# A change to a kernel

A Trainium2 kernel in raw Bass. Each change is traced through the code before it is run; then its result is given, and at the end why.

## The inputs

From the reference program:

~~~python
D_MODEL = 1024
BATCH = 1
SEQ = 1024
DEPTH = 1
DEC_BATCH = 8
DEC_SEQ = 8
PAST_LEN = 4096
PAGE_SIZE = 128
MLA_HEADS = 8
NOPE_DIM = 64
ROPE_DIM = 32
V_DIM = 64
Q_LORA = 384
KV_LORA = 256
MLA_WIDTH = MLA_HEADS * V_DIM
MLA_SCALE = (NOPE_DIM + ROPE_DIM) ** -0.5
ROPE_THETA = 10000.0
Q_BLOCK = 128
CONV_DIM = D_MODEL // 2
CONV_WIDTH = 3
MEM_LEN = 256
X_HEADS = 4
X_HEAD_DIM = 128
X_WIDTH = X_HEADS * X_HEAD_DIM
X_SCALE = X_HEAD_DIM ** -0.5
N_BRANCH = 3
NORM_EPS = 1e-6
DEEPNORM_ALPHA = (2 * DEPTH) ** 0.25
DEEPNORM_BETA = (8 * DEPTH) ** -0.25
NEG_INF = -1e30
SPLIT_SIZES = (Q_LORA, KV_LORA, ROPE_DIM, MLA_WIDTH,
               CONV_DIM, CONV_DIM, CONV_DIM, CONV_DIM,
               X_WIDTH, X_WIDTH, N_BRANCH * D_MODEL)
IN_COLS = int(sum(SPLIT_SIZES))
SPLIT_POINTS = tuple(int(v) for v in np.cumsum(SPLIT_SIZES)[:-1])
kernel_name = "hybrid_mla_shortconv_memxattn_step"
~~~

The reference program's inputs, by name, type and shape:

~~~text
x_prompt: float32 [1, 1024, 1024]
x_sample: float32 [8, 8, 1024]
mem_prompt: float32 [1, 256, 1024]
cache_ckv: float32 [1, 320, 128, 256]
cache_kr: float32 [1, 320, 128, 32]
cache_conv: float32 [1, 8, 2, 512]
cache_mem_k: float32 [1, 8, 256, 4, 128]
cache_mem_v: float32 [1, 8, 256, 4, 128]
page_table: int32 [8, 32]
w_in: float32 [1, 1024, 7328]
q_norm_g: float32 [1, 384]
kv_norm_g: float32 [1, 256]
w_uq: float32 [1, 384, 768]
w_uk: float32 [1, 256, 8, 64]
w_uv: float32 [1, 256, 8, 64]
conv_w: float32 [1, 3, 512]
w_mk: float32 [1, 1024, 512]
w_mv: float32 [1, 1024, 512]
w_p_mla: float32 [1, 512, 1024]
w_p_conv: float32 [1, 512, 1024]
w_p_x: float32 [1, 512, 1024]
w_o: float32 [1, 1024, 1024]
ln_g: float32 [1, 1024]
ln_b: float32 [1, 1024]
~~~

## The kernel

This version passes the check below. Parts that the changes do not touch are left out, as marked.

~~~python
from contextlib import ExitStack
import numpy as np
import concourse.bass as bass
from concourse import mybir
F32 = mybir.dt.float32
F32R = mybir.dt.float32r
I32 = mybir.dt.int32
ALU = mybir.AluOpType
ACT = mybir.ActivationFunctionType
AX = mybir.AxisListType.X
P = 128
BANK = 512
# ... lines 13 to 15 left out
SEQ, DECB, DECS, MEM = 1024, 8, 8, 256
CONV_W = 3
NS = DECB * DECS
T = SEQ + NS
NPT = SEQ // P
NT = NPT + 1
PAST, PAGE = 4096, 128
NPAGES = PAST // PAGE
H, NOPE, ROPE, VD = 8, 64, 32, 64
QK = NOPE + ROPE
HALF = ROPE // 2
QL, KVL = 384, 256
QT, CT = QL // P, KVL // P
MLAW, CONVD, XH, XD = H * VD, D // 2, 4, 128
XW = XH * XD
LAT = QL + KVL + ROPE
# ... lines 32 to 35 left out
NEG = -1e30
# ... lines 37 to 47 left out
def rows(i):
    return P if i < NPT else NS
# ... lines 50 to 53 left out
        self.nc, self.at = nc, at
# ... lines 55 to 61 left out
def project_latents(nc, ps, a, k, at):
# ... lines 63 to 72 left out
    k["uq"], k["ukv"] = m("p2_uq", [P, QT, H * QK]), m("p2_kv", [P, 2, CT, H * VD])
# ... lines 74 to 81 left out
    assert w_at + 4 * (2 * QT * H * QK + 4 * CT * H * VD) <= w_at + 8 * KT * LAT
    m = Map(nc, w_at)
    k["uqh"], k["uql"] = m("p2_uqh", [P, QT, H * QK], F32R), m("p2_uql", [P, QT, H * QK], F32R)
    k["kvh"], k["kvl"] = m("p2_kvh", [P, 2, CT, H * VD], F32R), m("p2_kvl", [P, 2, CT, H * VD], F32R)
# ... lines 86 to 91 left out
    krt, krs = m("p2_krt", [P, NT, ROPE]), m("p2_krs", [P, NT, ROPE])
    k["kr"] = m("p2_kr", [P, NT, ROPE])
# ... lines 94 to 96 left out
    with ExitStack() as c:
# ... lines 98 to 112 left out
        def _(sp):
# ... lines 114 to 122 left out
            def x_dma(i):
# ... lines 124 to 126 left out
                sp.dma_start(xs[0:rows(i), i % 2, :], src).then_inc(x_in[i % 2], 16)
# ... lines 128 to 156 left out
        def _(pe):
            pe.wait_ge(consts, 16)
            def turn(i):
                r = rows(i)
# ... lines 161 to 168 left out
            def latents(i):
                r, b = rows(i), 4 + 2 * (i % 2)
                tok = slice(i * P, i * P + r)
# ... lines 172 to 194 left out
            for h in range(XH):
                for n, (t0, tn) in enumerate(PIECES):
# ... lines 197 to 199 left out
                    wc = slice(h * P, (h + 1) * P)
# ... lines 201 to 206 left out
        def _(act):
            def x_hi(i):
                r = rows(i)
# ... lines 210 to 216 left out
            def squares(i):
                r = rows(i)
# ... lines 219 to 256 left out
        def _(dve):
            dve.memset(k["ssq"][NS:P, NT - 1, :], 1.0).then_inc(zeroed, 2)
# ... lines 259 to 262 left out
            def x_lo(i):
                r = rows(i)
                dve.wait_ge(xh_done, i + 1)
                src = ps[:, 2 * (i % 2):2 * (i % 2) + 2, :].rearrange("p b (j w) -> p (b j) w", w=P)
                tok = slice(i * P, i * P + r)
# ... lines 268 to 274 left out
            for i in range(NT):
                r, b = rows(i), 4 + 2 * (i % 2)
# ... lines 277 to 282 left out
            for j, n in ((0, QL), (1, KVL)):
                last = dve.tensor_scalar(ms[:, :, j:j + 1], k["ssq"][:, :, j:j + 1], 1.0 / n, EPS, ALU.mult, ALU.add)
# ... lines 285 to 289 left out
            for i in range(NT):
                r = rows(i)
# ... lines 292 to 306 left out
            for tt, r in ((slice(0, NPT), P), (slice(NPT, NT), NS)):
                dve.tensor_tensor(krt[0:r, tt], raw[0:r, tt], k["cos"][0:r, tt], ALU.mult)
                dve.tensor_tensor(krs[0:r, tt, 0:HALF], raw[0:r, tt, HALF:ROPE], k["sin"][0:r, tt, 0:HALF], ALU.mult)
                dve.tensor_tensor(krs[0:r, tt, HALF:ROPE], raw[0:r, tt, 0:HALF], k["sin"][0:r, tt, HALF:ROPE],
                                  ALU.mult).then_inc(kr_step, 1)
            dve.wait_ge(kr_step, 2)
            dve.tensor_tensor(kr[:, 0:NPT], krt[:, 0:NPT], krs[:, 0:NPT], ALU.add)
            dve.tensor_tensor(kr[0:NS, NPT], krt[0:NS, NPT], krs[0:NS, NPT], ALU.add)
# ... lines 315 to 317 left out
            dve.tensor_copy(k["cn"][:, :], tok[0:NS, NPT, QL:QL + KVL])
        @block.gpsimd
        def _(pool):
            for u in range(NW):
                hi, lo, t = halves(u)
                pool.wait_ge(wh_done, u + 1)
                mine = slice(0, CUT if u < KT else XW)
# ... lines 325 to 331 left out
def make_qkv(nc, ps, a, k, at):
    uqh, uql, kvh, kvl, kr, tok = k["uqh"], k["uql"], k["kvh"], k["kvl"], k["kr"], k["tok"]
    assert at <= k["qkv_at"] - 4 * (2 * QT * H * QK + 4 * CT * H * VD)
    m = Map(nc, k["qkv_at"])
    ch, cl = m("p2_ch", [P, 2, QT + CT, P], F32R), m("p2_cl", [P, 2, QT + CT, P], F32R)
    m = Map(nc, k["qkv_low"])
    t1, t2 = m("p2_t1", [P, H, ROPE]), m("p2_t2", [P, H, ROPE])
    m = Map(nc, k["qkv_at"] + 2 * 4 * 2 * (QT + CT) * P)
# ... lines 340 to 342 left out
    k["split_at"] = k["qkv_at"] + 2 * 4 * 2 * (QT + CT) * P
# ... lines 344 to 346 left out
    with ExitStack() as c:
# ... lines 348 to 355 left out
        def head_ends(n):
            part = HEAD_PARTS[n]
            hi, lo = (qh, ql) if part < 2 else (kh, kl)
            cols = slice((part % 2) * BANK, (part % 2 + 1) * BANK)
            return ps[0:QK, (2, 3, 0, 1)[n], :], hi[:, 0, cols], lo[:, 0, cols]
        @block.sync
        def _(sp):
            sp.dma_start(a["new_ckv_p"][0, 0].rearrange("(t p) c -> p t c", p=P),
                         tok[:, 0:NPT, QL:QL + KVL]).then_inc(out, 16)
            sp.dma_start(a["new_ckv_s"][0].rearrange("b s c -> (b s) c"),
                         tok[0:NS, NPT, QL:QL + KVL]).then_inc(out, 16)
            sp.dma_start(a["new_kr_p"][0, 0].rearrange("(t p) c -> p t c", p=P), kr[:, 0:NPT, :]).then_inc(out, 16)
            sp.dma_start(a["new_kr_s"][0].rearrange("b s c -> (b s) c"), kr[0:NS, NPT, :]).then_inc(out, 16)
            sp.wait_ge(out, 64)
        @block.tensor
        def _(pe):
            def turn(p):
                i = order[p]
                r, s = rows(i), p % 2
# ... lines 375 to 377 left out
                for t in range(QT + CT):
                    at_ = (2 * s, t * P) if t < QT else (2 * s + 1, (t - QT) * P)
                    last = pe.transpose(ps[:, at_[0], at_[1]:at_[1] + r], tok[0:r, i, t * P:(t + 1) * P],
                                        k["ident"][0:r, 0:r])
                if i == NPT:
                    last = pe.transpose(ps[0:ROPE, 2 * s + 1, CT * P:CT * P + r], kr[0:r, i, :], k["ident"][0:r, 0:r])
                last.then_inc(turned, 1)
            def queries(p):
                r, s = rows(order[p]), p % 2
# ... lines 387 to 390 left out
                for half in range(2):
                    cols = slice(half * 4 * QK, (half + 1) * 4 * QK)
# ... lines 393 to 397 left out
            def latent_part(p, j, done, kept):
                if p > 1:
                    pe.wait_ge(kept, p - 1)
                for t in range(CT):
                    for n, (x, w) in enumerate(((ch, kvh), (ch, kvl), (cl, kvh))):
                        last = pe.matmul(ps[:, 6 + j, :], x[:, p % 2, QT + t, :], w[:, j, t, :],
                                         start=(t == 0 and n == 0), stop=(t == CT - 1 and n == 2))
# ... lines 405 to 434 left out
        def _(act):
            def hi(p):
                i = order[p]
                r, s = rows(i), p % 2
# ... lines 439 to 444 left out
                c1 = ps[:, 2 * s + 1, 0:CT * P].rearrange("p (t w) -> p t w", w=P)
                nc.scalar.activation(ch[:, s, 0:QT, 0:r], c0[:, :, 0:r], ACT.Copy)
                last = nc.scalar.activation(ch[:, s, QT:QT + CT, 0:r], c1[:, :, 0:r], ACT.Copy)
                if i == NPT:
                    nc.scalar.activation(k["cnT"][:, :, :], c1[:, :, 0:r], ACT.Copy)
                    last = nc.scalar.activation(k["krT"][:, :], ps[0:ROPE, 2 * s + 1, CT * P:CT * P + r], ACT.Copy)
                last.then_inc(ch_done, 1)
            def keep_q(p):
                i = order[p]
                r = rows(i)
                act.wait_ge(q_done, p + 1)
                for half in range(2):
                    cols = slice(half * 4 * QK, (half + 1) * 4 * QK)
# ... lines 458 to 489 left out
        def _(dve):
            def lo(p):
                r, s = rows(order[p]), p % 2
# ... lines 493 to 498 left out
                c1 = ps[:, 2 * s + 1, 0:CT * P].rearrange("p (t w) -> p t w", w=P)
                dve.tensor_tensor(cl[:, s, 0:QT, 0:r], c0[:, :, 0:r], f32(ch[:, s, 0:QT, 0:r]), ALU.subtract)
                last = dve.tensor_tensor(cl[:, s, QT:QT + CT, 0:r], c1[:, :, 0:r], f32(ch[:, s, QT:QT + CT, 0:r]),
                                         ALU.subtract)
                last.then_inc(cl_done, 1)
            def rope(p):
                i = order[p]
                r = rows(i)
# ... lines 507 to 509 left out
                qr = (k["q"][:, i, :] if i < NPT else k["q_s"][:, :]).rearrange("p (h n) -> p h n", n=QK)[:, :, NOPE:QK]
                cos = k["cos"][0:r, i, :].unsqueeze(1).broadcast_to([r, H, ROPE])
                sin = k["sin"][0:r, i, :].unsqueeze(1).broadcast_to([r, H, ROPE])
                dve.tensor_tensor(t1[0:r], qr, cos, ALU.mult)
                dve.tensor_tensor(t2[0:r, :, 0:HALF], qr[:, :, HALF:ROPE], sin[:, :, 0:HALF], ALU.mult)
                dve.tensor_tensor(t2[0:r, :, HALF:ROPE], qr[:, :, 0:HALF], sin[:, :, HALF:ROPE], ALU.mult).then_inc(q_rope, 1)
                dve.wait_ge(q_rope, 2 * p + 1)
                dve.tensor_tensor(qr, t1[0:r], t2[0:r], ALU.add).then_inc(q_rope, 1)
            def key_rope(i):
                dve.tensor_copy(k["k"][:, i, :, NOPE:QK], kr[:, i, :].unsqueeze(1).broadcast_to([P, H, ROPE])
# ... lines 520 to 537 left out
def prompt_attention(nc, ps, a, k, at):
# ... lines 539 to 543 left out
    PR, PT, LAG = 8, 4, 3
# ... lines 545 to 576 left out
        both = [(2 * m, 0), (2 * m, 1), (2 * m + 1, 0), (2 * m + 1, 1)]
        return both if m < j else [both[0], both[1], both[3]]
    with ExitStack() as c:
# ... lines 580 to 582 left out
        scored, maxed, exped, recd, normed = sem("scored"), sem("maxed"), sem("exped"), sem("recd"), sem("normed")
# ... lines 584 to 591 left out
        def turn_ends(item):
            _, n, part = item
            hi, lo = (qh, ql) if part < 2 else (kh, kl)
            cols = slice((part % 2) * BANK, (part % 2 + 1) * BANK)
# ... lines 596 to 606 left out
        def _(pe):
# ... lines 608 to 627 left out
            def scores(n):
                h, i = units[n]
                s, b = h % 2, 2 * (n % 2)
                if h and n % NPT == 0:
                    pe.wait_ge(lo_done, 4 * h - 1)
                elif h and n % NPT == 2:
                    pe.wait_ge(lo_done, 4 * h)
                if n >= 2:
                    pe.wait_ge(exped, n - 1)
                q = slice(i * P, (i + 1) * P)
                for ck in range(i // 4 + 1):
                    k0, kn = ck * BANK, min(BANK, (i + 1) * P - ck * BANK)
                    diag = ck == i // 4
                    for j, (x, w) in enumerate(((qh, kh), (qh, kl), (ql, kh))):
                        last = pe.matmul(ps[:, b + ck, 0:kn], x[:, s, q], w[:, s, k0:k0 + kn],
                                         start=(j == 0), stop=(j == 2 and not diag))
                    if diag:
                        last = pe.matmul(ps[:, b + ck, kn - P:kn], id_r[:, :], caus_r[:, :], start=False, stop=True)
                last.then_inc(scored, 1)
# ... lines 647 to 660 left out
            for g in range(NB + LAG):
                if g < NB:
                    scores(2 * g)
                if not pairs(g - LAG):
                    scores(2 * g + 1)
                    for item in turns(g):
                        turn(item)
                for x, pair in enumerate(pairs(g - LAG)):
                    for item in pair:
                        turn_probs(item)
                    if x == 0 and g < NB:
                        scores(2 * g + 1)
# ... lines 673 to 681 left out
        def _(act):
            def high(item):
                act.wait_ge(turned, place[item] + 1)
                if item[1] >= 2:
                    act.wait_ge(scored, (item[1] - 1) * NPT)
# ... lines 687 to 725 left out
        def _(dve):
# ... lines 727 to 737 left out
            def row_max(n):
                w, b = (units[n][1] + 1) * P, 2 * (n % 2)
                dve.wait_ge(scored, n + 1)
# ... lines 741 to 749 left out
            def join(g):
# ... lines 751 to 756 left out
                dve.tensor_tensor(out[:, q0:QB], ps[0:VD, 6 + g % 2, q0:QB], low[:, g % 2, q0:QB],
                                  ALU.add).then_inc(y_done, 1)
# ... lines 759 to 783 left out
G = NPAGES // 4
NG = DECB * G
LAG, NAT, RAWR, PRE = G + 2, G + 11, 8, 16
def decode_space(nc, k, at):
    e = {}
    m = Map(nc, at)
    e["qlat"], e["qrope"] = m("p5_qlat", [P, CT, H, NS]), m("p5_qrope", [P, H, NS])
    e["mask"] = m("p5_mask", [H * DECS, DECB, NS])
    e["pages"], e["rows"] = m("p5_pages", [P, DECB * NPAGES], I32), m("p5_rows", [P, NG], I32)
    e["row_in"] = m("p5_row_in", [P, 1])
    e["raw_r"] = m("p5_rawr", [P, RAWR, 4 * ROPE])
    e["end"] = k["top"] + 4 * QT * H * QK - 16 * NAT * KVL
    assert m.at <= e["end"]
    m = Map(nc, e["end"])
    e["raw_c"] = m("p5_rawc", [P, NAT, 4, KVL])
    e["raw_in"] = [k["sem"](f"p5_raw_in{j}") for j in range(NAT)]
    e["raw_r_in"] = [k["sem"](f"p5_raw_r_in{j}") for j in range(RAWR)]
    return e
def load_pages(sp, a, e, regs, n):
    s = n % NAT
# ... lines 804 to 809 left out
def gather_rotary(nc, a, e, n):
    rows_in = a["cache_kr"].rearrange("o n (p a) c -> (o n p) (a c)", a=4)
    nc.gpsimd.indirect_dma_start(e["raw_r"][:, n % RAWR, :], None, rows_in,
                                 bass.IndirectOffsetOnAxis(e["rows"][:, n:n + 1], 0),
                                 bounds_check=32 * a["cache_ckv"].shape[1] - 1).then_inc(e["raw_r_in"][n % RAWR], 16)
def cross_prompt(nc, ps, a, k, at, e):
# ... lines 816 to 821 left out
    kT = m("p4_kT", [P, XH, MEM])
    PR = 4
    pr, pt = m("p4_pr", [P, PR, MEM]), m("p4_pt", [P, 2, MT, BANK])
    wukT, qsT = m("p5_wukT", [NOPE, H, KVL]), m("p5_qsT", [NOPE, H, NS])
# ... lines 826 to 829 left out
    with ExitStack() as c:
# ... lines 831 to 836 left out
        k_turned, kt_done = sem("k_turned"), sem("kt_done")
        scored, maxed, exped, recd = sem("scored"), sem("maxed"), sem("exped"), sem("recd")
# ... lines 839 to 842 left out
        def _(sp):
# ... lines 844 to 847 left out
            sp.dma_start(e["mask"][:, :, :], a["new_mask"]).then_inc(got, 16)
# ... lines 849 to 858 left out
        def _(pe):
# ... lines 860 to 864 left out
            for h in range(H):
                last = pe.transpose(ps[0:QK, 4, h * NS:(h + 1) * NS], k["q_s"][:, h * QK:(h + 1) * QK],
                                    k["ident"][0:NS, 0:NS])
            last.then_inc(q_turned, 1)
            for t in range(CT):
# ... lines 870 to 873 left out
            for kind in range(2):
                if kind:
                    pe.wait_ge(q_kept, 1)
                    pe.wait_ge(uk_kept, 1)
                    for t in range(CT):
                        for h in range(H):
                            last = pe.matmul(ps[:, 7 - 3 * t, h * NS:(h + 1) * NS], wukT[:, h, t * P:(t + 1) * P],
# ... lines 881 to 895 left out
            pe.wait_ge(kt_done, 1)
            pe.wait_ge(kv_kept, 4)
            def scores(n):
                i, h = units[n]
                if n >= 3:
                    pe.wait_ge(exped, n - 2)
                pe.matmul(ps[:, n % 3, 0:MEM], k["qx"][:, h, i * P:(i + 1) * P], kT[:, h, :],
                          start=True, stop=True).then_inc(scored, 1)
# ... lines 904 to 921 left out
            for n in range(NU + 5):
                if n < NU:
                    scores(n)
# ... lines 925 to 960 left out
        def _(dve):
            dve.wait_ge(q_turned, 1)
            q = ps[:, 4, :].rearrange("p (h w) -> p h w", w=NS)
            dve.tensor_copy(qsT[:, :, :], q[0:NOPE])
            for j in range(4):
                last = dve.tensor_copy(qrope[j * ROPE:(j + 1) * ROPE, :, :], q[NOPE:QK])
            last.then_inc(q_kept, 1)
            dve.wait_ge(uk_turned, 1)
            for z in range(2):
                for t in range(CT):
# ... lines 971 to 974 left out
            for j in range(4):
                part = slice(32 * j, 32 * (j + 1))
                last = dve.tensor_scalar(e["rows"][part, :], e["pages"][part, :].rearrange("p (n z) -> p n z", z=4)[:, :, j],
                                         32.0, e["row_in"][part, :], ALU.mult, ALU.add)
            last.then_inc(rows_done, 1)
            for kind in range(2):
                if kind:
                    dve.wait_ge(lat_done, 1)
                    for t in range(CT):
# ... lines 984 to 989 left out
            dve.tensor_copy(kT[:, :, :].rearrange("p h w -> p (h w)"),
                            ps[:, 4:6, :].rearrange("p b w -> p (b w)")).then_inc(kt_done, 1)
            for n in range(NU + 1):
                if n < NU:
                    dve.wait_ge(scored, n + 1)
# ... lines 995 to 1018 left out
def late_space(nc, k, e):
# ... lines 1020 to 1026 left out
    def x_free(part, t):
        lo = x_at + 4 * T * (part * KT + t) - e["end"]
        slots = range(lo // (16 * KVL), min((lo + 4 * T - 1) // (16 * KVL), NAT - 1) + 1)
        return max(max(n for n in range(NG) if n % NAT == s) for s in slots) + 1
    late["x_free"] = x_free
    return late
def decode_attention(nc, ps, a, k, at, e, late):
    m = Map(nc, at)
    STEPS = range(0, NG + LAG + 2, 2)
    side_of = {n: j + 1 for j, n in enumerate(n for n in STEPS if n + 2 < NG or (n - LAG) % G == 0)}
    R = H * DECS
    HK = BANK // 2
    raw_c, raw_r, raw_in, raw_r_in = e["raw_c"], e["raw_r"], e["raw_in"], e["raw_r_in"]
    qlat, qrope, mask, wuv = e["qlat"], e["qrope"], e["mask"], k["ukv"][:, 1]
    kT, rT = m("p5_kT", [P, 8, BANK]), m("p5_rT", [P, 4, P])
    sc, zero = m("p5_sc", [P, NAT, HK]), m("p5_zero", [P, HK])
    sn = m("p5_sn", [R, 2, NS])
    pt = m("p5_pt", [P, 2, 2, P])
    ptn = m("p5_ptn", [NS, 2, R])
    qc, qr = m("p5_qc", [P, 2, CT, R]), m("p5_qr", [P, 2, 4, R])
    gmax, nmax, mh = m("p5_gmax", [P, 2, G + 2]), m("p5_nmax", [P, 2]), m("p5_mh", [P, 2])
    tots, tot, rec = m("p5_tots", [P, 2, G + 1]), m("p5_tot", [P, 2]), m("p5_rec", [R, 2])
    tlow, tsum = m("p5_tlow", [R, 2]), m("p5_tsum", [R, 2])
    olow, osum = m("p5_olow", [R, KVL]), m("p5_osum", [R, KVL])
    oT = m("p5_oT", [P, CT, H, NS])
    assert m.at <= k["kv_at"]
    with ExitStack() as c:
        sem = lambda n: k["sem"]("p5_" + n)
        turned, kt_done = sem("turned"), sem("kt_done")
        r_turned, rt_done = sem("r_turned"), sem("rt_done")
        q_ready, cleared = sem("q_ready"), sem("cleared")
        scored, s_done = sem("scored"), sem("s_done")
        upper, shifted, low_max, maxed, exped = (sem("upper"), sem("shifted"), sem("low_max"), sem("maxed"),
                                                 sem("exped"))
        tot_done, tot_shift, tot_sum, recd = sem("tot_done"), sem("tot_shift"), sem("tot_sum"), sem("recd")
        p_turned, pt_done = sem("p_turned"), sem("pt_done")
        pv_done, olow_done, osum_done = sem("pv_done"), sem("olow_done"), sem("osum_done")
        o_normed, y_done = sem("o_normed"), sem("y_done")
        block = c.enter_context(nc.Block())
        item = lambda b, g: b * (G + 1) + g
        @block.sync
        def _(sp):
            regs = [sp.alloc_register(f"page{j}") for j in range(4)]
            for n in range(PRE, NG):
                if n >= NAT:
                    sp.wait_ge(pv_done, n - NAT + 1)
                load_pages(sp, a, e, regs, n)
                b = n - (NG - 2 * G)
                if 0 <= b < KV_EARLY:
                    load_mem(sp, a, late["kv"][:, b], b, k["kv_early"][b])
            for part, t in X_EARLY:
                sp.wait_ge(pv_done, late["x_free"](part, t))
                load_x(sp, k, late, part, t)
        @block.tensor
        def _(pe):
            def turn(n):
                s = n % NAT
                pe.wait_ge(raw_in[s], 64 * (n // NAT + 1))
                for t in range(CT):
                    u = CT * n + t
                    if u >= 3:
                        pe.wait_ge(kt_done, u - 2)
                    for j in range(4):
                        last = pe.transpose(ps[:, u % 3, j * P:(j + 1) * P], raw_c[:, s, j, t * P:(t + 1) * P],
                                            k["ident"][:, :])
                    last.then_inc(turned, 1)
            def turn_side(n):
                p = n - LAG
                if n in side_of:
                    pe.wait_ge(rt_done, side_of[n])
                for x in (n + 2, n + 3):
                    if x < NG:
                        pe.wait_ge(raw_r_in[x % RAWR], 16 * (x // RAWR + 1))
                        last = pe.transpose(ps[:, 3, x % 2 * P:(x % 2 + 1) * P], raw_r[:, x % RAWR, :], k["ident"][:, :])
                if 0 <= p < NG and p % G == 0:
                    pe.wait_ge(exped, p // G * (G + 1) + 1)
                    last = pe.transpose(ps[0:NS, 3, 2 * P:2 * P + R], sn[:, p // G % 2, :], k["ident"][0:R, 0:R])
                if p >= G and p % G == 0:
                    pe.wait_ge(o_normed, p // G)
                    for t in range(CT):
# ... lines 1107 to 1116 stand in the diff
                for t in range(CT):
# ... lines 1118 to 1133 stand in the diff
                        pe.matmul(o, qc[:, q, t, :], k["cnT"][:, t, :], start=(t == 0), stop=False)
                    pe.matmul(o, qr[0:ROPE, q, 0, :], k["krT"][:, :], start=False, stop=True).then_inc(scored, 1)
            def turn_probs(p):
                pe.wait_ge(exped, p // G * (G + 1) + 3 + p % G)
                if p:
                    pe.wait_ge(pt_done, p // 2)
                for w in range(4):
                    last = pe.transpose(ps[:, 6, w * P:(w + 1) * P], sc[:, (p + w // 2) % NAT, w % 2 * P:(w % 2 + 1) * P],
                                        k["ident"][:, :])
                last.then_inc(p_turned, 1)
            def values(n):
                b, g = n // G, n % G
                pe.wait_ge(pt_done, n // 2 + 1)
                if g == 0:
                    if b:
                        pe.wait_ge(osum_done, b)
                    pe.matmul(ps[0:R, 7, 0:KVL], ptn[:, b % 2, :], k["cn"][:, :], start=True, stop=False)
                for f in range(2):
                    for e in range(2):
                        last = pe.matmul(ps[e * R:(e + 1) * R, 7, 0:KVL], pt[:, n % 2, f, e * R:(e + 1) * R],
                                         raw_c[:, n % NAT, 2 * e + f, :], start=(g == 0 and f == 0 and e == 1),
                                         stop=(g == G - 1 and f == 1))
                last.then_inc(pv_done, 1)
            turn(0)
            turn(1)
            turn_side(-2)
            for n in STEPS:
                p = n - LAG
                for x in (n + 2, n + 3):
                    if x < NG:
                        turn(x)
                if n in side_of:
# ... lines 1166 to 1174 stand in the diff
            pe.wait_ge(rt_done, len(side_of) + 1)
            for h in range(H):
                for t in range(CT):
                    last = pe.matmul(ps[0:VD, 0, h * NS:(h + 1) * NS], wuv[:, t, h * VD:(h + 1) * VD], oT[:, t, h, :],
                                     start=(t == 0), stop=(t == CT - 1))
            last.then_inc(y_done, 1)
        @block.scalar
        def _(act):
            def copies(n):
                for t in range(CT):
                    u = CT * n + t
                    act.wait_ge(turned, u + 1)
                    if n >= 4:
                        act.wait_ge(scored, item((n - 4) // G, (n - 4) % G) + 1)
                    nc.scalar.activation(kT[:, u % 8, :], ps[:, u % 3, :], ACT.Copy).then_inc(kt_done, 1)
            def exps(b, g):
                act.wait_ge(maxed, b + 1)
                if g == -1 and b >= 2:
                    act.wait_ge(tot_done, b - 1)
                r = R if g < 0 else P
                x = sn[:, b % 2, :] if g < 0 else sc[:, (b * G + g) % NAT, :]
                nc.scalar.activation(x, x, ACT.Exp, bias=nmax[0:r, b % 2:b % 2 + 1],
                                     accum_out=tots[0:r, b % 2, g + 1:g + 2]).then_inc(exped, 1)
            copies(0)
            copies(1)
            for n in STEPS:
                b, g = n // G, n % G
                for x in (n + 2, n + 3):
                    if x < NG:
                        copies(x)
                if G <= n < NG + G:
                    if g == 0:
                        exps(b - 1, -1)
                    exps(b - 1, g)
                    exps(b - 1, g + 1)
                p = n - LAG + 1
                if 0 <= p < NG and p % G == G - 1:
                    s = p // G
                    act.wait_ge(pv_done, (s + 1) * G)
                    if s:
                        act.wait_ge(osum_done, s)
                    nc.scalar.activation(olow[:, :], ps[R:2 * R, 7, 0:KVL], ACT.Copy).then_inc(olow_done, 1)
        @block.vector
        def _(dve):
            def queries(b):
                s = b % 2
                if b >= 2:
                    dve.wait_ge(scored, item(b - 2, G) + 1)
                tok = slice(b * DECS, (b + 1) * DECS)
                for t in range(CT):
                    dve.tensor_copy(qc[:, s, t, :].rearrange("p (h w) -> p h w", w=DECS), qlat[:, t, :, tok])
                for j in range(4):
                    part = slice(j * ROPE, (j + 1) * ROPE)
                    last = dve.tensor_copy(qr[part, s, j, :].rearrange("p (h w) -> p h w", w=DECS), qrope[part, :, tok])
                last.then_inc(q_ready, 1)
            def side(n):
                p = n - LAG
                dve.wait_ge(r_turned, side_of.get(n, 0) + 1)
                if n + 2 < NG:
                    if n >= 2:
                        dve.wait_ge(scored, item((n - 1) // G, (n - 1) % G) + 1)
                    x = (n + 2) % 4
                    last = dve.tensor_copy(rT[:, x:x + 2, :].rearrange("p g w -> p (g w)"), ps[:, 3, 0:2 * P])
                if 0 <= p < NG and p % G == 0:
                    last = dve.tensor_copy(ptn[:, p // G % 2, :], ps[0:NS, 3, 2 * P:2 * P + R])
                if p >= G and p % G == 0:
                    b = p // G - 1
                    src = ps[:, 3, 5 * R:(5 + CT) * R].rearrange("p (t h w) -> p t h w", h=H, w=DECS)
                    for t in range(CT):
                        last = dve.tensor_copy(oT[:, t, :, b * DECS:(b + 1) * DECS], src[:, t])
                last.then_inc(rt_done, 1)
            def keep_scores(n):
                b, g = n // G, n % G
                it = item(b, g)
                dve.wait_ge(scored, it + 1)
                if n >= NAT:
                    dve.wait_ge(p_turned, (n - NAT) // 2 + 1)
                if g == 0 and b >= 2:
                    dve.wait_ge(maxed, b - 1)
                dve.tensor_tensor_reduce(sc[:, n % NAT, :], ps[:, 4 + it % 2, 0:HK], zero[:, :], 1.0, -3e38,
                                         ALU.add, ALU.max, gmax[:, b % 2, g:g + 1]).then_inc(s_done, 1)
                if g == G - 1:
                    it += 1
                    s = b % 2
                    dve.wait_ge(s_done, it)
                    if b >= 2:
                        dve.wait_ge(shifted, b - 1)
                    dve.tensor_reduce(mh[R:P, s:s + 1], gmax[R:P, s, 0:G], AX, ALU.max).then_inc(upper, 1)
                    dve.wait_ge(scored, it + 1)
                    if b >= 2:
                        dve.wait_ge(p_turned, (b - 2) * G // 2 + 1)
                    dve.tensor_tensor_reduce(sn[:, s, :], ps[0:R, 4 + it % 2, 0:NS], mask[:, b, :], 1.0, -3e38,
                                             ALU.add, ALU.max, gmax[0:R, s, G:G + 1]).then_inc(s_done, 1)
                    dve.wait_ge(upper, b + 1)
                    if b >= 2:
                        dve.wait_ge(low_max, b - 1)
                    dve.tensor_copy(gmax[0:R, s, G + 1:G + 2], mh[R:P, s:s + 1]).then_inc(shifted, 1)
                    dve.wait_ge(shifted, b + 1)
                    dve.wait_ge(s_done, it + 1)
                    if b >= 2:
                        dve.wait_ge(exped, (b - 1) * (G + 1))
                    dve.tensor_reduce(nmax[0:R, s:s + 1], gmax[0:R, s, :], AX, ALU.max, negate=True).then_inc(low_max, 1)
                    dve.wait_ge(low_max, b + 1)
                    dve.tensor_copy(nmax[R:P, s:s + 1], nmax[0:R, s:s + 1]).then_inc(maxed, 1)
            def probs(p):
                dve.wait_ge(p_turned, p // 2 + 1)
                if p:
                    dve.wait_ge(pv_done, p)
                dve.tensor_copy(pt[:, :, :, :].rearrange("p g f w -> p (g f w)"), ps[:, 6, :]).then_inc(pt_done, 1)
            def total(b):
                s = b % 2
                dve.wait_ge(exped, (b + 1) * (G + 1))
                if b >= 2:
                    dve.wait_ge(tot_shift, b - 1)
                    dve.wait_ge(o_normed, b - 1)
                dve.tensor_reduce(tot[:, s:s + 1], tots[:, s, :], AX, ALU.add).then_inc(tot_done, 1)
                dve.wait_ge(tot_done, b + 1)
                dve.tensor_copy(tlow[:, s:s + 1], tot[R:P, s:s + 1]).then_inc(tot_shift, 1)
                dve.wait_ge(tot_shift, b + 1)
                dve.tensor_tensor(tsum[:, s:s + 1], tot[0:R, s:s + 1], tlow[:, s:s + 1], ALU.add).then_inc(tot_sum, 1)
                dve.wait_ge(tot_sum, b + 1)
                dve.reciprocal(rec[:, s:s + 1], tsum[:, s:s + 1]).then_inc(recd, 1)
            def finish(b):
                dve.wait_ge(olow_done, b + 1)
                if b:
                    dve.wait_ge(rt_done, side_of[b * G + LAG] + 1)
                dve.tensor_tensor(osum[:, :], ps[0:R, 7, 0:KVL], olow[:, :], ALU.add).then_inc(osum_done, 1)
                dve.wait_ge(osum_done, b + 1)
                dve.wait_ge(recd, b + 1)
                dve.tensor_scalar(osum[:, :], osum[:, :], rec[:, b % 2:b % 2 + 1], None, ALU.mult).then_inc(o_normed, 1)
            dve.memset(zero[:, :], 0.0)
            dve.memset(qr[:, :, :, :], 0.0)
            dve.memset(tots[:, :, :], 0.0).then_inc(cleared, 1)
            dve.wait_ge(cleared, 1)
            queries(0)
            side(-2)
            for n in STEPS:
                b, g = n // G, n % G
                p = n - LAG
                if n in side_of:
                    side(n)
                if 0 <= p < NG:
                    probs(p)
                    if p % G == 4:
                        total(p // G)
                for x in (n, n + 1):
                    if x < NG:
                        keep_scores(x)
                if g == 4 and b + 1 < DECB:
                    queries(b + 1)
                if 0 <= p < NG and p % G == G - 2:
                    finish(p // G)
            dve.wait_ge(y_done, 1)
            src = ps[0:VD, 0, :].rearrange("p (j z w) -> p j z w", z=2, w=NS)
            for z in range(2):
                dve.tensor_copy(k["y_mla"][z * VD:(z + 1) * VD, :, SEQ:T], src[:, :, z, :])
        @block.gpsimd
        def _(pool):
            for n in range(RAWR, NG):
                pool.wait_ge(r_turned, (n - RAWR) // 2 + 1)
                gather_rotary(nc, a, e, n)
def merge_jobs():
    jobs = []
    for br, z0 in ((1, C_ZC), (2, C_ZX), (0, C_ZM)):
        for j in range(4):
            if br == 1:
                jobs += [("c", br, j, C_C + j * P), ("h", br, j, C_H + j * P), ("b", br, j, C_B + j * P)]
            jobs.append(("z", br, j, z0 + j * P))
        gates = [("gate", br, d, C_G + br * D + d * P) for d in range(KT)]
        projs = [("proj", br, d, d * P) for d in range(KT)]
        jobs += gates + projs if br == 0 else [job for pair in zip(gates, projs) for job in pair]
    return jobs
UK, RAW, HL, ST, EARLY = 4, 4, 6, 8, 4
def merge_units(jobs):
    return [(j, u) for j, job in enumerate(jobs) for u in range(1 if job[0] == "proj" else 2)]
# ... lines 1350 to 1376 left out
def cross_decode(nc, ps, a, k, at, e):
# ... lines 1378 to 1383 left out
    R = P // XH
    kv_late = m("p6_kv", [P, DECB - KV_EARLY, 2, MT, XW])
    kT = m("p6_kT", [P, 2, XH, MEM])
    q = m("p6_q", [P, DECB, XH, R])
# ... lines 1388 to 1396 left out
    with ExitStack() as c:
# ... lines 1398 to 1400 left out
        k_turned, kt_low, kt_high, scored, maxed, exped, recd = (
            sem("k_turned"), sem("kt_low"), sem("kt_high"), sem("scored"), sem("maxed"), sem("exped"), sem("recd"))
# ... lines 1403 to 1427 left out
        def _(pe):
# ... lines 1429 to 1438 left out
            def scores(b):
                pe.wait_ge(kt_low, b + 1)
                pe.wait_ge(kt_high, b + 1)
                if b == 0:
                    pe.wait_ge(q_done, XH)
                if b:
                    pe.wait_ge(exped, b)
                for h in range(XH):
                    last = pe.matmul(ps[h * R:(h + 1) * R, 4, 0:MEM], q[:, b, h, :], kT[:, b % 2, h, :], start=True,
                                     stop=True, tile_position=(0, h * R))
                last.then_inc(scored, 1)
# ... lines 1450 to 1456 left out
            def values(b):
# ... lines 1458 to 1460 left out
                for j in range(MT):
                    for h in range(XH):
                        last = pe.matmul(ps[h * R:(h + 1) * R, 6, 0:XD], pt[:, b % 2, j, h * R:(h + 1) * R],
                                         kv(b)[:, 1, j, h * XD:(h + 1) * XD], start=(j == 0), stop=(j == MT - 1),
                                         tile_position=(0, h * R))
# ... lines 1466 to 1478 left out
            for r in range(DECB + 4):
                in_step(((r, turn), (r - 1, scores), (r - 2, turn_probs), (r - 3, values), (r - 4, turn_out)))
# ... lines 1481 to 1483 left out
        def _(act):
            def keys(b):
                act.wait_ge(k_turned, b + 1)
                if b >= 2:
                    act.wait_ge(scored, b - 1)
                nc.scalar.activation(kT[:, b % 2, 2:4, :].rearrange("p h w -> p (h w)"), ps[:, 2 * (b % 2) + 1, :],
# ... lines 1490 to 1509 left out
        def _(dve):
# ... lines 1511 to 1515 left out
            def keys(b):
                dve.wait_ge(k_turned, b + 1)
                if b >= 2:
                    dve.wait_ge(scored, b - 1)
                dve.tensor_copy(kT[:, b % 2, 0:2, :].rearrange("p h w -> p (h w)"), ps[:, 2 * (b % 2), :]
                                ).then_inc(kt_low, 1)
            def maxima(b):
                dve.wait_ge(scored, b + 1)
# ... lines 1524 to 1539 left out
            def keep_y(b):
                dve.wait_ge(o_turned, b + 1)
                src = ps[:, 7, 0:P].rearrange("p (h w) -> p h w", w=R)
# ... lines 1543 to 1554 left out
def merge(nc, ps, a, k, e):
# ... lines 1556 to 1586 left out
    with ExitStack() as c:
# ... lines 1588 to 1602 left out
        def wo_part(w):
            return slice(w // 2 * P, (w // 2 + 1) * P), slice(w % 2 * BANK, (w % 2 + 1) * BANK)
        @block.sync
        def _(sp):
# ... lines 1607 to 1616 left out
            def r_dma(i):
                if i >= 2:
                    sp.wait_ge(h_done, i - 1)
                sp.dma_start(xr[0:rows(i), i % 2, :], x_src(i, "x_prompt", "x_sample")).then_inc(r_in[i % 2], 16)
# ... lines 1621 to 1625 left out
            for i in range(NT):
                if i + 2 < NT:
                    r_dma(i + 2)
                for cut in range(1 if i < NT - 1 else 2):
                    cols = slice(0, D) if i < NT - 1 else slice(cut * BANK, (cut + 1) * BANK)
                    sp.wait_ge(ready, i + cut + 1)
                    sp.dma_start(x_src(i, "y_p", "y_s")[:, cols], hb[0:rows(i), i % 2, cols]).then_inc(out[i % 2], 16)
# ... lines 1633 to 1636 left out
        def _(pe):
# ... lines 1638 to 1655 left out
            for i in range(NT):
                r = rows(i)
# ... lines 1658 to 1688 left out
        def _(act):
# ... lines 1690 to 1719 left out
            for i in range(NT):
                r = rows(i)
# ... lines 1722 to 1738 left out
        def _(dve):
# ... lines 1740 to 1758 left out
            for g, (n, i) in enumerate(pieces):
# ... lines 1760 to 1762 left out
                if g >= TAIL:
# ... lines 1764 to 1774 left out
                    dve.tensor_tensor(z, z, mt[:, j, t0:t0 + tn], ALU.add).then_inc(zed, 1)
# ... lines 1776 to 1787 left out
                if kind == "h":
# ... lines 1789 to 1804 left out
                    for w in range(CONV_W):
# ... lines 1806 to 1808 left out
                        for x, y in ((pp[:, w:w + SEQ], co[:, 0:SEQ]), (pd[:, :, w:w + DECS], cd)):
                            if w:
                                last = dve.scalar_tensor_tensor(out=y, in0=x, scalar=tap, in1=y, op0=ALU.mult, op1=ALU.add)
# ... lines 1812 to 1844 left out
                elif kind == "proj":
# ... lines 1846 to 1852 left out
                    else:
# ... lines 1854 to 1857 left out
                        dve.tensor_tensor(dst, dst, x, ALU.add).then_inc(summed, 1)
# ... lines 1859 to 1865 left out
            for i in range(NT):
                r, s = rows(i), i % 2
# ... lines 1868 to 1872 left out
                if i < NT - 1:
                    dve.wait_ge(o_done, i + 1)
                    src = ps[0:r, 2 * s:2 * s + 2, :].rearrange("p b w -> p (b w)")
                    dve.scalar_tensor_tensor(out=h, in0=xr[0:r, s, :], scalar=ALPHA, in1=src, op0=ALU.mult,
                                             op1=ALU.add).then_inc(h_done, 1)
# ... lines 1878 to 1880 left out
                else:
                    for half in range(2):
                        cols = slice(half * BANK, (half + 1) * BANK)
                        dve.wait_ge(o_done, i + 1 + half)
                        dve.scalar_tensor_tensor(out=h[:, cols], in0=xr[0:r, s, cols], scalar=ALPHA,
                                                 in1=ps[0:r, 2 * s + half, :], op0=ALU.mult, op1=ALU.add).then_inc(h_done, 1)
# ... lines 1887 to 1892 left out
                dve.tensor_scalar(one(ve), mv[0:r, s, 1:2], EPS, None, ALU.add).then_inc(eps_in, 1)
# ... lines 1894 to 1897 left out
                for cut in range(n_cut):
                    cols = slice(cut * D // n_cut, (cut + 1) * D // n_cut)
# ... lines 1900 to 1904 left out
                    dve.scalar_tensor_tensor(out=h[:, cols], in0=h[:, cols], scalar=one(rs), in1=b_b[0:r, cols],
                                             op0=ALU.mult, op1=ALU.add).then_inc(ready, 1)
def hybrid_step(nc, a):
    with ExitStack() as c:
        ps = c.enter_context(nc.psum_tensor("ps", [P, 8, BANK], F32))
# ... lines 1910 to 1924 left out
        k |= {"ssq": keep("ssq", [P, NT, 2]), "q_s": keep("q_s", [NS, H * QK]), "qx_s": keep("qx_s", [P, XH, NS])}
# ... lines 1926 to 1932 left out
        k["top"] = TOP - 4 * (QT * H * QK + 2 * CT * H * VD)
        attn = Map(nc, keep.at)
        k["cos"], k["sin"] = attn("cos", [P, NT, ROPE]), attn("sin", [P, NT, ROPE])
        k["cnT"], k["krT"], k["cn"] = attn("cnT", [P, CT, NS]), attn("krT", [ROPE, NS]), attn("cn", [NS, KVL])
# ... lines 1937 to 1959 left out
def tables():
    pos = np.zeros((NT, P), np.float32)
    pos[:NPT] = np.arange(SEQ, dtype=np.float32).reshape(NPT, P)
    pos[NPT, :NS] = np.tile(PAST + np.arange(DECS, dtype=np.float32), DECB)
    freq = np.float32(10000.0) ** (-np.arange(HALF, dtype=np.float32) * np.float32(2.0 / ROPE))
# ... lines 1965 to 1970 left out
    new = np.full((H, DECS, DECB, DECB, DECS), NEG)
    for b in range(DECB):
        for s in range(DECS):
            new[:, s, b, b, :s + 1] = 0.0
    new = new.reshape(H * DECS, DECB, NS)
    row_in = (np.arange(P) % 32)[:, None]
    return {"ident": np.eye(P), "cos": cos, "sin": sin, "causal": causal, "new_mask": new,
# ... lines 1978 to 1981 left out
_OUTS = [("y_p", (1, SEQ, D)), ("y_s", (DECB, DECS, D)), ("new_ckv_p", (1, 1, SEQ, KVL)),
         ("new_kr_p", (1, 1, SEQ, ROPE)), ("new_conv_p", (1, 1, 2, CONVD)), ("new_mem_k", (1, 1, MEM, XH, XD)),
         ("new_mem_v", (1, 1, MEM, XH, XD)), ("new_ckv_s", (1, DECB, DECS, KVL)),
         ("new_kr_s", (1, DECB, DECS, ROPE)), ("new_conv_s", (1, DECB, 2, CONVD))]
# ... lines 1986 to 1999 left out
~~~

## The check

Each version is built for the chip and then run in the instruction-level simulator with its race detector on. The run must end, and the outputs must be finite and agree with the reference within bounds. A version can fail by a data race, a semaphore race, a deadlock, NaN or inf, wrong values, a read of memory that it has not written, or a refusal by the build. The simulator fills memory that was never written with NaN and refuses most reads of bytes that still belong to an earlier tile.

## Change 1, to the kernel above

~~~diff
--- before.py
+++ after.py
@@ -1107,10 +1107,9 @@
                         w = slice((5 + t) * R, (6 + t) * R)
                         last = pe.transpose(ps[:, 3, w], osum[:, t * P:(t + 1) * P], k["ident"][0:R, 0:R])
                 last.then_inc(r_turned, 1)
-            def scores(n):
+            def latent_scores(n):
                 b, g = n // G, n % G
                 it, q = item(b, g), b % 2
-                bank = 4 + it % 2
                 pe.wait_ge(q_ready, b + 1)
                 if it >= 2:
                     pe.wait_ge(s_done, it - 1)
@@ -1118,16 +1117,26 @@
                     u = CT * n + t
                     pe.wait_ge(kt_done, u + 1)
                     for e in range(2):
-                        pe.matmul(ps[e * R:(e + 1) * R, bank, 0:HK], qc[:, q, t, :], kT[:, u % 8, e * HK:(e + 1) * HK],
-                                  start=(t == 0), stop=False)
+                        pe.matmul(ps[e * R:(e + 1) * R, 4 + it % 2, 0:HK], qc[:, q, t, :],
+                                  kT[:, u % 8, e * HK:(e + 1) * HK], start=(t == 0), stop=False)
+            def rotary_scores(n, j):
+                b, g = n // G, n % G
+                rows, (e, f) = slice(j * ROPE, (j + 1) * ROPE), divmod(j, 2)
+                return pe.matmul(ps[e * R:(e + 1) * R, 4 + item(b, g) % 2, f * P:(f + 1) * P], qr[rows, b % 2, j, :],
+                                 rT[rows, n % 4, :], start=False, stop=(f == 1), tile_position=(j * ROPE, e * R))
+            def scores(n):
+                b = n // G
+                latent_scores(n)
+                latent_scores(n + 1)
                 pe.wait_ge(rt_done, n // 2 + 1)
-                for f in range(2):
-                    for e in range(2):
-                        last = pe.matmul(ps[e * R:(e + 1) * R, bank, f * P:(f + 1) * P], qr[:, q, 2 * e + f, :],
-                                         rT[:, n % 4, :], start=False, stop=(f == 1))
-                last.then_inc(scored, 1)
-                if g == G - 1:
-                    it += 1
+                for x, j in ((n, 0), (n, 2), (n + 1, 1), (n + 1, 3)):
+                    rotary_scores(x, j)
+                rotary_scores(n, 1)
+                rotary_scores(n, 3).then_inc(scored, 1)
+                rotary_scores(n + 1, 0)
+                rotary_scores(n + 1, 2).then_inc(scored, 1)
+                if (n + 1) % G == G - 1:
+                    it, q = item(b, G), b % 2
                     pe.wait_ge(s_done, it - 1)
                     o = ps[0:R, 4 + it % 2, 0:NS]
                     for t in range(CT):
@@ -1166,9 +1175,8 @@
                     turn_side(n)
                 if 0 <= p < NG:
                     turn_probs(p)
-                for x in (n, n + 1):
-                    if x < NG:
-                        scores(x)
+                if n < NG:
+                    scores(n)
                 for x in (p, p + 1):
                     if 0 <= x < NG:
                         values(x)
~~~

### Trace

1. The diff, hunk by hunk.
- Hunk 1: `scores(n)` is renamed `latent_scores(n)` and the local `bank` is dropped; the waits on `q_ready` and `s_done` stay inside it.
- Hunk 2: the latent matmuls name `4 + it % 2` directly. New `rotary_scores(n, j)` issues a 32-row matmul from `qr[rows, b % 2, j, :]` and `rT[rows, n % 4, :]` into `ps[e*R:(e+1)*R, 4 + item % 2, f*P:(f+1)*P]` with `tile_position=(j * ROPE, e * R)`. New `scores(n)` handles n and n+1 together: both latent parts, one `rt_done` wait, eight rotary matmuls, two `scored` increments, then the new-token block under `(n + 1) % G == G - 1`. It touches banks 4 and 5, `kT`, `qc`, `qr`, `rT`.
- Hunk 3: the loop over `(n, n + 1)` becomes `if n < NG: scores(n)`.

2. Constants. G = 8, NG = 64, R = 64, HK = 256, CT = 2, `item(b, g) = 9b + g`. n is even, so n and n+1 share b and receive items of opposite parity. n=0: items 0, 1, banks 4, 5. n=8: items 9, 10, banks 5, 4. n=62: items 69, 70, banks 5, 4. `n < NG` with even n covers 0..63, the same set as before.

3. Removed and moved waits. The old `rt_done >= n // 2 + 1` had the same value for n and n+1, so one wait covers both `rT` slots. The counts of `scored` are unchanged: n gives it+1, n+1 gives it+2, the new-token block gives one more. For n=6, `item(0, 8)` = 8 equals the old `it += 1` from 7, and `q = b % 2` is the same. The name `rows` inside `rotary_scores` is local and shadows the module function only there.

4. Does hoisting `latent_scores(n + 1)` ahead of the first `scored` increment close a cycle? For n+1 the PE waits `s_done >= it`, where it is the item of n; that is the completion of item it-1. At n=2 it needs `s_done >= 2`, given by `keep_scores(1)` in DVE step 0, which needs only `scored >= 2`. At n=8, n+1 needs `s_done >= 9`: the `sn` reduce in `keep_scores(7)`, needing `scored >= 9` from PE step 6. It also waits `kt_done >= 2(n+1)+2`; `copies(n + 1)` waits `scored >= item(n-3) + 1`, already given two steps earlier, and `turn(n + 1)` was issued in step n-2. The new-token block at n=6 waits `s_done >= 7`, from `keep_scores(6)`, which needs `scored >= 7`, incremented earlier in the same call. No wait depends on an increment issued after it.

5. Readers against the bank order. The sequence is (n,0), (n,2), (n+1,1), (n+1,3), (n,1), (n,3)+inc, (n+1,0), (n+1,2)+inc. The Trainium skill, "TensorE: Matmul & The Clock Gate", states that matmuls start and finish in program order, so an increment on the last one covers the earlier ones. After the first increment DVE reads the bank of n while the PE writes only the bank of n+1. The `rT` overwrite in `side(n)` waits `scored >= item(n-1) + 1`, the second increment of the previous pair, which follows every rotary read of that pair. Those accesses are ordered.

6. Values. `qr` is zeroed by `dve.memset(qr[:, :, :, :], 0.0)` and `queries` fills only `qr[part, s, j, :]` with part = 32j..32j+32. The old 128-row contraction therefore summed only those 32 rows. `divmod(j, 2)` gives j = 2e+f, the old index `2 * e + f`. Accumulation: the t == 0 latent matmuls carry `start=True` over columns 0:256 of quadrants 0-1 (e=0) and 2-3 (e=1) of their own bank; `latent_scores(n + 1)` starts in the other bank and leaves the bits of n alone. Every rotary write lands on set bits. The arithmetic matches the old code.

7. Legality of the tiles. `lhsT` is [32, 64], the moving operand [32, 128], both starting at partition 32j; the output starts at partition 0 or 64. Positions are (0,0), (32,0), (64,64), (96,64), each matching the start partitions of its operands, which is the condition for a tile position. Whether the builder accepts a 32×64 tile in fp32 or a row at 96, the Trainium skill does not say beyond listing 0/32/64/96 as positions.

8. Do different row tiles write one bank at once? The tensor page cited in step 5 states that matmuls in distinct row groups run concurrently, starting a few ns apart; program order bounds start and end but does not separate them. The writes for n=0, as (row tile, bank, quadrants, columns):
- M1 (0,0): row 0, bank 4, quadrants 0-1, 0:128
- M2 (0,2): row 64, bank 4, quadrants 2-3, 0:128
- M3 (1,1): row 32, bank 5, quadrants 0-1, 128:256
- M4 (1,3): row 96, bank 5, quadrants 2-3, 128:256
- M5 (0,1): row 32, bank 4, quadrants 0-1, 128:256
- M6 (0,3): row 96, bank 4, quadrants 2-3, 128:256
- M7 (1,0): row 0, bank 5, quadrants 0-1, 0:128
- M8 (1,2): row 64, bank 5, quadrants 2-3, 0:128

No `wait_ge` stands between any two of the eight.

9. Testing the pairs. The Trainium skill, "PSUM — Partial Sum Buffer", quotes that different row tiles may not access one bank at the same time and that software must synchronise them, and reports a measured collision for two row tiles of one tiling mode in one bank × quadrant. At bank level M1 and M2 break this directly: adjacent, rows 0 and 64, both bank 4. At the finer level, M1 (row 0) and M5 (row 32) share bank 4, quadrants 0-1; M2 and M6 share quadrants 2-3; M3 and M7, M4 and M8 do the same in bank 5. Disjoint columns do not help, as the collision is by bank × quadrant.

10. Is anything holding M5 behind M1? M5 shares row tile 32 with M3, and M3 completes after M1 in program order, which appears to be the intent of the interleave. No page states that a matmul on the same tile starts only after the earlier one has finished writing; the tensor page describes the drain of one matmul overlapping the fill of the next. No semaphore exists on this path, so M1 and M5 are unsynchronised writes from different row tiles. The old code used full 128-row matmuls only, so this hazard is new.

11. The new-token block. Its first matmul has `start=(t == 0)` into the bank of n (item 8, bank 4 at n=6) after `s_done >= 7`, which follows the completion of M6 and the DVE read. Its 32-row `krT` matmul is unchanged. Nothing further arises here.

12. Weighing. Waits, counts, operands and values close in steps 3 to 7. The open fault is the set of row-tiled writes into banks 4 and 5 without a wait, present at n=0 and on every later step. A build refusal of the tile shape remains possible but has no printed support. A pass would need the detector to judge by quadrant and also accept the same-tile chain M1, M3, M5 as order. The forecast is a PSUM bank conflict between TensorE row tiles in the first `scores(0)`.

Verdict before the run: it fails with a data race (chance of passing: 33 in 100).

### Result

The version failed with a data race.

~~~text
PsumBankConflict: PSUM bank conflict (core 0): PE WRITE(ps) and the earlier PE WRITE(ps) both use PSUM bank 4, partitions 0-31, and nothing orders them: the earlier instruction is PE instruction #2269 and engine PE is only synchronized with PE instructions through #2246. PSUM collision: two Tensor Engine matmuls from different row tiles (stationary operands at SBUF partitions 0 and 32, tiling mode 32x64) write the same PSUM bank quadrant (partitions 0-63 and 0-63) without ordering. The PE array runs different row tiles of one tiling mode concurrently; on trn2 this is NRT error 1004 (PSUM_COLLISION) at 4 or more fp32 columns per matmul and silently wrong sums at 1-2 columns.
Prior Instruction I-7423 :  PE Matmult wait:S[p5_rt_done]>=1 out=[dt.float32@ps_set+2048:[[4096, 64], [1, 128]]] in=[dt.float32@p5_rT_5867_set:[[512, 32], [1, 128]], dt.float32@p5_qr_5874_set:[[512, 32], [1, 64]]] start_tensor_calc=False stop_tensor_calc=False tile_size=(32, 64) tile_position=(0, 0) 
Current Instruction I-7427 :  PE Matmult out=[dt.float32@ps_set+2176:[[4096, 64], [1, 128]]] in=[dt.float32@p5_rT_5867_set+16384:[[512, 32], [1, 128]], dt.float32@p5_qr_5874_set+16448:[[512, 32], [1, 64]]] start_tensor_calc=False stop_tensor_calc=True tile_size=(32, 64) tile_position=(32, 0) 
~~~

## Trying a fix

Step 9 found it: I-7423 is M1 and I-7427 is M5, rows 0 and 32 in bank 4. PE is synchronized only through #2246, before M1 (#2269). A completion wait must precede M5 to M8. `stop` should also follow the swapped order on n + 1.

~~~diff
--- before.py
+++ after.py
@@ -1057,4 +1057,5 @@
         q_ready, cleared = sem("q_ready"), sem("cleared")
         scored, s_done = sem("scored"), sem("s_done")
+        half_scored = sem("half_scored")
         upper, shifted, low_max, maxed, exped = (sem("upper"), sem("shifted"), sem("low_max"), sem("maxed"),
                                                  sem("exped"))
@@ -1124,5 +1125,5 @@
                 rows, (e, f) = slice(j * ROPE, (j + 1) * ROPE), divmod(j, 2)
                 return pe.matmul(ps[e * R:(e + 1) * R, 4 + item(b, g) % 2, f * P:(f + 1) * P], qr[rows, b % 2, j, :],
-                                 rT[rows, n % 4, :], start=False, stop=(f == 1), tile_position=(j * ROPE, e * R))
+                                 rT[rows, n % 4, :], start=False, stop=(f != n % 2), tile_position=(j * ROPE, e * R))
             def scores(n):
                 b = n // G
@@ -1131,5 +1132,7 @@
                 pe.wait_ge(rt_done, n // 2 + 1)
                 for x, j in ((n, 0), (n, 2), (n + 1, 1), (n + 1, 3)):
-                    rotary_scores(x, j)
+                    last = rotary_scores(x, j)
+                last.then_inc(half_scored, 1)
+                pe.wait_ge(half_scored, n // 2 + 1)
                 rotary_scores(n, 1)
                 rotary_scores(n, 3).then_inc(scored, 1)
~~~

M4 completes after M1 to M3, so one wait per pair orders all four conflicting pairs, M1-M5, M2-M6, M3-M7 and M4-M8. Within each half, writes from different rows differ in bank or quadrant. The next pair is held by `s_done`. Counts run 1 to 32 and the increment precedes its wait, so no cycle arises. One more semaphore is needed against a total resting partly on left-out lines. A quadrant-level detector should accept this; a hidden second fault is the remaining risk. Chance of passing: 86 in 100.

The patched version passed the check.

The run confirms that the wait cures the collision in the check; the patched version was not run on a chip. It gives up the overlap of M1 to M4 with M5 to M8, more order than M5 alone needs. The `stop` edit was not tested alone and is unproven.

## Why change 1 failed

The rule is in the message and in the Trainium skill, "PSUM — Partial Sum Buffer": two row tiles of one tiling mode must not write one bank × quadrant unsynchronised. Before the change the rotary products contracted all 128 rows of the zero-padded `qr`, so they were not 32-row tiles. At 128 fp32 columns an overlap raises error 1004 on a chip; whether this spacing overlaps there is not run.

The trace in hindsight. The forecast was right, and steps 9 and 10 decided it. One sentence of step 10 is false: the old code did not use "full 128-row matmuls only", since its new-token block already had the 32-row matmul on `qr[0:ROPE, q, 0, :]` and `krT`, as step 11 says. That matmul uses row tile 0 alone, so the hazard between row tiles of `scores` is still new with the change.

The result settles step 7's doubt: the 32×64 tiles were built. It settles step 10's doubt for the simulator: the chain M1, M3, M5 does not count as order.

Step 9's bank-level suspicion, M1 against M2, was not reported, though M2 comes before M5. The patched version keeps that pair, in one bank and different quadrants, with no wait between, and passes, so the simulator judges by quadrant; on a chip it is not run. Pairs M2/M6, M3/M7 and M4/M8 break the same rule by the code, though the failing run stopped before them; the one wait orders them too.

To carry over. When a change turns full-height matmuls into row tiles with `tile_position`, list (row tile, bank, quadrants) for each write. Two row tiles of one tiling mode can collide in one bank × quadrant, even at disjoint columns, unless an explicit drain stands between them or the later write follows a wait that covers the completion of the earlier one. Row tiles in different banks or quadrants need no such wait in this check, and interleaving other matmuls between them is not synchronisation.
